# A change to a kernel

A Trainium2 kernel in raw Bass. Each change is traced through the code before it is run; then its result is given, and at the end why.

## The inputs

From the reference program:

~~~python
D_MODEL = 1024
BATCH = 1
SEQ = 1024
DEPTH = 2
DEC_BATCH = 8
DEC_SEQ = 4
PAST_LEN = 512
PAGE_SIZE = 128
N_MIXERS = 2
N_A_LAYERS = (DEPTH + 1) // 2
N_B_LAYERS = DEPTH // 2
N_HEADS = 8
HEAD_DIM = D_MODEL // N_HEADS
N_KV_HEADS = 2
GROUP = N_HEADS // N_KV_HEADS
IDX_HEADS = 8
IDX_DIM = 64
TOPK_MAX = 256
Q_BLOCK = 128
POOL_WINDOWS = (2, 4, 8, 16)
N_POOL_GROUPS = len(POOL_WINDOWS)
POOL_GROUP_DIM = D_MODEL // N_POOL_GROUPS
POOL_STATE = max(POOL_WINDOWS) - 1
D_FF = 4 * D_MODEL
RMS_EPS = 1e-6
Q_W = N_HEADS * HEAD_DIM
KV_W = N_KV_HEADS * HEAD_DIM
QI_W = IDX_HEADS * IDX_DIM
PROJ_SPLITS = (Q_W, Q_W + KV_W, Q_W + 2 * KV_W, Q_W + 2 * KV_W + QI_W, Q_W + 2 * KV_W + QI_W + IDX_DIM)
D_PROJ = Q_W + 2 * KV_W + QI_W + IDX_DIM + IDX_HEADS
kernel_name = 'dsa_pool_hybrid_step'
_drawn_inputs = setup_inputs
def setup_inputs(seed: int = 0) -> dict:
    key = jax.random.key(seed)
    ks = jax.random.split(key, 24)
    f32 = jnp.float32
    n_pages = PAST_LEN // PAGE_SIZE
    n_used = DEC_BATCH * n_pages
    n_pool = n_used + n_used // 4
    def nrm(k, shape, s):
        return jax.random.normal(k, shape, f32) * s
    page_table = jax.random.permutation(ks[6], n_pool)[:n_used].reshape(DEC_BATCH, n_pages).astype(jnp.int32)
    return {
        'x_prompt': nrm(ks[0], (BATCH, SEQ, D_MODEL), 1.0),
        'x_sample': nrm(ks[1], (DEC_BATCH, DEC_SEQ, D_MODEL), 1.0),
        'cache_k': nrm(ks[2], (N_A_LAYERS, n_pool, PAGE_SIZE, N_KV_HEADS, HEAD_DIM), 1.0),
        'cache_v': nrm(ks[3], (N_A_LAYERS, n_pool, PAGE_SIZE, N_KV_HEADS, HEAD_DIM), 1.0),
        'cache_kidx': nrm(ks[4], (N_A_LAYERS, n_pool, PAGE_SIZE, IDX_DIM), 1.0),
        'state_pool': nrm(ks[5], (N_B_LAYERS, DEC_BATCH, POOL_STATE, D_MODEL), 1.0),
        'page_table': page_table,
        'c_prompt': nrm(ks[7], (BATCH, D_MODEL), 1.0),
        'c_sample': nrm(ks[8], (DEC_BATCH, D_MODEL), 1.0),
        'norm_mix_g': 1.0 + nrm(ks[9], (DEPTH, D_MODEL), 0.05),
        'norm_ffn_g': 1.0 + nrm(ks[10], (DEPTH, D_MODEL), 0.05),
        'w_mod': nrm(ks[11], (DEPTH, D_MODEL, 6 * D_MODEL), 0.5 * D_MODEL ** -0.5),
        'b_mod': nrm(ks[12], (DEPTH, 6 * D_MODEL), 0.02),
        'dsa_w_in': nrm(ks[13], (N_A_LAYERS, D_MODEL, D_PROJ), D_MODEL ** -0.5),
        'dsa_w_o': nrm(ks[14], (N_A_LAYERS, N_HEADS * HEAD_DIM, D_MODEL), (N_HEADS * HEAD_DIM) ** -0.5),
        'pool_w': nrm(ks[15], (N_B_LAYERS, N_POOL_GROUPS, POOL_GROUP_DIM, POOL_GROUP_DIM), POOL_GROUP_DIM ** -0.5),
        'pool_scale': 1.0 + nrm(ks[16], (N_B_LAYERS, D_MODEL), 0.1),
        'w_up': nrm(ks[17], (DEPTH, D_MODEL, D_FF), D_MODEL ** -0.5),
        'w_down': nrm(ks[18], (DEPTH, D_FF, D_MODEL), D_FF ** -0.5),
        'final_norm_g': 1.0 + nrm(ks[19], (D_MODEL,), 0.05),
    }
def setup_inputs(seed=0):
    import zlib
    import numpy as np
    out = dict(_drawn_inputs(seed))
    spreads = {}
    factors = {}
    for name, (base, spread) in spreads.items():
        noise = np.random.default_rng([zlib.crc32(name.encode()), seed]).standard_normal(out[name].shape)
        drawn = base * np.exp(spread * noise) if base else spread * noise
        out[name] = __import__('jax').numpy.asarray(drawn.astype(out[name].dtype))
    for name, factor in factors.items():
        out[name] = (out[name] * factor).astype(out[name].dtype)
    return out
~~~

## The kernel

This version passes the check below. Parts that the changes do not touch are left out, as marked.

~~~python
from contextlib import ExitStack
import numpy as np
import concourse.bass as bass
from concourse import mybir
ALU = mybir.AluOpType
ACT = mybir.ActivationFunctionType
F32 = mybir.dt.float32
F32R = mybir.dt.float32r
I32 = mybir.dt.int32
D = 1024
SEQ = 1024
NB = 8
# ... lines 13 to 16 left out
HEADS = 8
HD = 128
KV = 2
GROUP = HEADS // KV
# ... lines 21 to 24 left out
QW, KW, IW = HEADS * HD, KV * HD, IH * ID
EPS = 1e-6
P = 128
KT8 = D // P
NS = NB * DT
ROWS = SEQ + NS
NC = 3
CW = ROWS // NC
LASTP = SEQ - 2 * CW
TILES = SEQ // P
NVEC = 6 * KT8
UNIT = KT8 * P
# ... lines 37 to 46 left out
LATE, EARLY = slice(0, 4), slice(4, 7)
LATE_V, LATE_A, EARLY_A, EARLY_V = [0, 1], [2, 3], [4, 5], 6
SIGNED = slice(2, 6)
# ... lines 50 to 52 left out
AHEAD = 3
FB = 8
U_IN, N_IN = 0, 17
U_Q = 9
U_KIWI = 6
U_O = U_IN + N_IN
U_MLP0 = U_O + 16
# ... lines 60 to 113 left out
def hybrid_step(nc, x_prompt, x_sample, cache_k, cache_v, cache_kidx, state_pool, page_table, c_prompt, c_sample,
# ... lines 115 to 117 left out
    with ctx:
        top = [(nc.sbuf_base + 63) // 64 * 64]
        def at(name, shape, dt, offset):
            assert offset + 4 * int(np.prod(shape[1:])) <= nc.sbuf_usable_end, name
            return nc.alloc_sbuf_tensor_at(name, shape, dt, offset=offset)
        def sb(name, shape, dt=F32):
            offset = top[0]
            top[0] = (offset + 4 * int(np.prod(shape[1:])) + 31) // 32 * 32
            return at(name, shape, dt, offset)
        def region(start):
            here = [start]
            def put(name, shape, dt=F32):
                offset = here[0]
                here[0] = (offset + 4 * int(np.prod(shape[1:])) + 31) // 32 * 32
                return at(name, shape, dt, offset)
# ... lines 133 to 143 left out
        x = sb("x", [P, KT8, ROWS])
        wraw = sb("wraw", [P, 2, UNIT])
        whi = sb("whi", [P, 2, UNIT], F32R)
        wlo = sb("wlo", [P, 2, UNIT], F32R)
        r1 = top[0]
        hhi = sb("hhi", [P, KT8, ROWS], F32R)
# ... lines 150 to 155 stand in the diff
        kiwi = top[0]
        ki2 = sb("ki2", [P, ROWS])
        wi = sb("wi", [P, ROWS])
        vt = at("vt", [P, KV, ROWS], F32, kiwi)
        put = region(r1)
# ... lines 161 to 169 left out
        assert mrow.manual_sbuf_range[1] <= s1
        put = region(s1)
        hf = put("hf", [P, KT8, ROWS])
        n1 = hf.manual_sbuf_range[1]
# ... lines 174 to 181 left out
        put = region(s1)
        hidh = put("hidh", [P, 4, ROWS], F32R)
        hidl = put("hidl", [P, 4, ROWS], F32R)
        assert hidl.manual_sbuf_range[1] <= n1
        put = region(relu.manual_sbuf_range[0])
        hrow = put("hrow", [P, 2, SEQ])
        assert hrow.manual_sbuf_range[1] <= squ.manual_sbuf_range[1]
        put = region(squ.manual_sbuf_range[1])
        band = put("band", [P, B_ALL])
        hrow_p = at("hrow_p", [PS, D], F32, hrow.manual_sbuf_range[0])
        srow = put("srow", [NB * PS, D])
        hrow_s = at("hrow_s", [P, D], F32, hlo.manual_sbuf_range[0] + 7 * 4 * ROWS)
        root_sb = at("root_sb", [P, SEQ], F32, hlo.manual_sbuf_range[0] + 5 * 4 * ROWS)
        tt2 = at("tt2", [P, 2, SEQ], F32, diag.manual_sbuf_range[0])
        assert tt2.manual_sbuf_range[1] <= tt.manual_sbuf_range[1]
        put = region(r1)
        yrow = put("yrow", [P, 4, D])
        put = region(x.manual_sbuf_range[0])
# ... lines 200 to 209 left out
        assert ptb.manual_sbuf_range[1] <= x.manual_sbuf_range[1]
        ki_hi = at("ki_hi", [P, SEQ], F32R, tie.manual_sbuf_range[0])
        ki_lo = at("ki_lo", [P, SEQ], F32R, tie_run.manual_sbuf_range[0])
        junk_a = at("junk_a", [P, SEQ], F32, tie.manual_sbuf_range[0])
        junk_v = at("junk_v", [P, SEQ], F32, tie_run.manual_sbuf_range[0])
        put = region(s1)
        mraw_q = [put(f"mraw_q{i}", [P, KT8, 256]) for i in range(3)]
        mrow_q = put("mrow_q", [P, 2, 256])
        assert mrow_q.manual_sbuf_range[1] <= n1
        put = region(s1)
# ... lines 220 to 224 left out
        assert moved.manual_sbuf_range[1] <= n1
        qa = at("qa", [P, 2, IH // 2, P], F32R, wlo.manual_sbuf_range[0])
        qb = at("qb", [P, 2, IH // 2, P], F32R, qa.manual_sbuf_range[1])
        assert qb.manual_sbuf_range[1] <= wlo.manual_sbuf_range[1]
        mraw_w = [at(f"mraw_w{i}", [P, KT8, 256], F32, t.manual_sbuf_range[0]) for i, t in enumerate((wraw, whi))]
        put = region(qi.manual_sbuf_range[0])
        mraw_i = [put(f"mraw_i{i}", [P, KT8, 256]) for i in range(2)]
        kpg = put("kpg", [P, 2, PAGES, KW])
        assert kpg.manual_sbuf_range[1] <= wi.manual_sbuf_range[1]
        put = region(r1)
        ssm = put("ssm", [P, 2, SL])
        qps = put("qps", [P, NB, KV, HEADS * DT])
# ... lines 237 to 239 left out
        kts = put("kts", [P, 2, KV, PAST])
        assert kts.manual_sbuf_range[1] <= s1
        put = region(kts.manual_sbuf_range[0])
        vn = put("vn", [DT, NB, KW])
        mks = put("mks", [P, 2, SL])
        pts = put("pts", [P, 2, PAGES + 1, P])
        assert pts.manual_sbuf_range[1] <= s1
        put = region(r1)
# ... lines 248 to 254 stand in the diff
        def wide(i):
            return pair[i][:, :, :].rearrange("p a b -> p (a b)")
        ident = cst[:, C_ID:C_ID + P]
        def score_of(t):
# ... lines 259 to 276 left out
        down_ready, down_empty = sem("down_ready"), sem("down_empty")
# ... lines 278 to 308 left out
        p_t, p_copied, pv_ready, pv_empty = sem("p_t"), sem("p_copied"), sem("pv_ready"), sem("pv_empty")
        split_hi, vlo, gated, lo_done = sem("split_hi"), sem("vlo"), sem("gated"), sem("lo_done")
# ... lines 311 to 383 left out
        def raw_count(u):
            return 16 * (u // 2 + 1)
# ... lines 386 to 392 left out
        def split_unit_hi(act, u, slot, landed, free):
            act.wait_ge(raw_in[slot], landed)
            if free is not None:
                act.wait_ge(*free)
            act.activation(whi[:, slot, :], wraw[:, slot, :], ACT.Copy).then_inc(hi_ready, 1)
        def split_unit_lo(pool, u, slot):
            pool.wait_ge(hi_ready, u + 1)
            pool.tensor_tensor(wlo[:, slot, :], wraw[:, slot, :], whi[:, slot, :], ALU.subtract).then_inc(lo_ready, 1)
# ... lines 401 to 404 left out
        def norm_rows(pe, sn):
            def ready(c, k):
# ... lines 407 to 412 left out
            return ready
        def products(pe, out, slot, w, cols, ks, hi, lo, c, ready=None):
            wh = whi[:, slot, :].rearrange("p (k c) -> p k c", c=w)
            wl = wlo[:, slot, :].rearrange("p (k c) -> p k c", c=w)
            r = slice(c * CW, (c + 1) * CW)
            for n, (kw, kr) in enumerate(ks):
                if ready is not None:
                    ready(c, kr)
# ... lines 421 to 425 left out
        def residual(dve, g, c, d, layer, gate, ps=None):
            dve.wait_ge(down_ready, g + 1)
# ... lines 428 to 442 left out
        def residual_end(dve, gate_count, d):
            dve.wait_ge(gated, gate_count)
            xs = x[:, d, SEQ:ROWS]
# ... lines 446 to 455 left out
        def part_cols(n, part):
            return slice(0, TILES + 1) if n not in PHASED else (slice(0, 6), slice(6, TILES + 1))[part]
# ... lines 458 to 481 left out
        ROW0 = [P * t for t in range(TILES)] + [ROWS - P]
        ROW0_PHASED = [0, P, 2 * P, 3 * P, 4 * P, FRONT - P, FRONT, FRONT + P, ROWS - P]
# ... lines 484 to 486 left out
        def norm_tensor(pe, n, part=0):
            cols = part_cols(n, part)
            for t in range(cols.start, cols.stop):
# ... lines 490 to 492 left out
                ins = pe.matmul(stat(n, slice(t, t + 1)), acc_rows[:, r:r + P], cst[:, C_ONE:C_ONE + 1],
# ... lines 494 to 565 left out
        def split_rows_scalar(act, n, layer, shift):
            tb = T_BASE[split_norms[n]]
            for i in range(24):
                if i == 16:
                    act.wait_ge(t_ready, tb + 17)
                    act.activation(hhi[:, :, SEQ:ROWS], ts[:], ACT.Copy).then_inc(hh_ready, 1)
                act.wait_ge(t_ready, tb + i + 1 + i // 16)
                shifted(act, i, layer, shift, hhi).then_inc(hh_ready, 1)
        def split_rows_vector(dve, n, layer, shift):
            sn = split_norms[n]
            base = H_BASE[sn]
            def lower(i):
# ... lines 578 to 581 left out
                dve.scalar_tensor_tensor(out=hlo[:, d, r], in0=tt[:, i % 4, 0:w],
                                         scalar=mod[:, layer, shift + d, 0:1], in1=hhi[:, d, r],
                                         op0=ALU.add, op1=ALU.subtract).then_inc(lo_done, 1)
            norm_diagonals(dve, n)
            for i in range(24):
                if i == 16:
                    sample_scaled(dve, n, layer, shift, ts[:]).then_inc(t_ready, 1)
                    dve.wait_ge(hh_ready, base + 17)
                    dve.tensor_tensor(hlo[:, :, SEQ:ROWS], ts[:], hhi[:, :, SEQ:ROWS],
                                      ALU.subtract).then_inc(hs_done, 1)
# ... lines 592 to 612 left out
        def front_lower(dve, k, layer, shift):
            dve.wait_ge(hh_ready, H_BASE[SN1] + k + 1)
            dve.scalar_tensor_tensor(out=hlo[:, k, 0:FRONT], in0=tt_front[:, k % 2, :],
                                     scalar=mod[:, layer, shift + k, 0:1], in1=hhi[:, k, 0:FRONT],
                                     op0=ALU.add, op1=ALU.subtract).then_inc(lo_done, 1)
        def back_scalar(act, layer, shift):
            act.wait_ge(t_ready, T_BASE[SN1] + KT8 + 1)
            act.activation(hhi[:, :, SEQ:ROWS], ts[:], ACT.Copy).then_inc(hh_ready, 1)
# ... lines 621 to 624 left out
        def back_vector(dve, layer, shift):
            def lower(k):
                dve.wait_ge(hh_ready, H_BASE[SN1] + KT8 + 1 + k + 1)
                dve.scalar_tensor_tensor(out=hlo[:, k, FRONT:SEQ], in0=tt[:, k % 4, 0:BACK],
                                         scalar=mod[:, layer, shift + k, 0:1], in1=hhi[:, k, FRONT:SEQ],
                                         op0=ALU.add, op1=ALU.subtract).then_inc(lo_done, 1)
            sample_scaled(dve, 1, layer, shift, ts[:]).then_inc(t_ready, 1)
            for k in range(KT8):
# ... lines 633 to 637 left out
                if k == 1:
                    dve.wait_ge(hh_ready, H_BASE[SN1] + KT8 + 1)
                    dve.tensor_tensor(hlo[:, :, SEQ:ROWS], ts[:], hhi[:, :, SEQ:ROWS], ALU.subtract).then_inc(hs_done, 1)
# ... lines 641 to 647 left out
        with nc.Block() as block:
# ... lines 649 to 721 left out
            def _(act):
                act.wait_ge(crow_t, 1)
                act.activation(cexp[:], bank(6)[:, 0:72], ACT.Exp, scale=-1.0).then_inc(cexp_done, 1)
                for i in range(TILES + 1):
                    act.wait_ge(xt_ready, i + 1)
                    n = P if i < TILES else NS
                    act.activation(x[:, :, i * P:i * P + n],
                                   wide(i % 2).rearrange("p (k c) -> p k c", k=KT8)[:, :, 0:n],
                                   ACT.Copy).then_inc(xt_done, 1)
# ... lines 731 to 767 left out
        with nc.Block() as block:
            @block.sync
            def _(sp):
# ... lines 771 to 788 left out
                sp.dma_start(v_p[0, 0].rearrange("(i p) g d -> p i (g d)", p=P), vr[:, 0:TILES, :]).then_inc(out_st, 16)
                sp.dma_start(v_s[0].rearrange("b t g d -> (b t) (g d)"), vr[0:NS, TILES, :]).then_inc(vs_st, 16)
# ... lines 791 to 793 left out
            def _(act):
# ... lines 795 to 797 left out
                def rows_of_v(s):
                    act.wait_ge(vt_t, s + 1)
                    g, i = divmod(s, 2)
                    if s < 4:
                        act.activation(vr[:, 4 * i:4 * i + 4, g * P:(g + 1) * P],
                                       bank(6 + s % 2).rearrange("p (i c) -> p i c", i=4), ACT.Copy).then_inc(vr_done, 1)
                    else:
                        g = s - 4
                        act.activation(vr[0:NS, TILES, g * P:(g + 1) * P], bank(6 + s % 2)[0:NS, 0:P],
                                       ACT.Copy).then_inc(vr_done, 1)
                act.dma_start(y_prompt[0].rearrange("(k p) c -> p k c", p=P), x[:, :, 0:SEQ]).then_inc(x_out, 16)
                act.dma_start(spill_s, x[:, :, SEQ:ROWS]).then_inc(x_out, 16)
# ... lines 810 to 826 left out
            def _(pe):
# ... lines 828 to 842 left out
                for u, c in FIRST:
                    products(pe, turn_bank(u, c)[:, 0:CW], u, P, slice(0, P), [(k, k) for k in range(KT8)],
                             hhi, hlo, c, ready=norm_rows(pe, 0)).then_inc(down_ready, 1)
# ... lines 846 to 849 left out
                for u in range(2, U_Q):
# ... lines 851 to 853 left out
                    for c in range(NC):
                        g = G_IN + 3 * u + c
                        pe.wait_ge(down_empty, g - 2)
                        products(pe, bank(3 + c)[0:m, 0:CW], u % 2, P, slice(0, m),
                                 [(k, k) for k in range(KT8)], hhi, hlo, c).then_inc(down_ready, 1)
# ... lines 859 to 871 left out
            def _(dve):
                split_rows_vector(dve, 0, 0, 0)
                for p, (u, c) in enumerate(FIRST):
                    dve.wait_ge(down_ready, p + 1)
                    dve.tensor_copy(vt[:, u, c * CW:(c + 1) * CW],
                                    turn_bank(u, c)[:, 0:CW]).then_inc(down_empty, 1)
                for u in range(2, U_Q):
                    dst = u_in_dst(u, kt, qt, qi)
                    for c in range(NC):
                        g = G_IN + 3 * u + c
                        r = slice(c * CW, (c + 1) * CW)
                        dve.wait_ge(down_ready, g + 1)
# ... lines 884 to 910 left out
        with nc.Block() as block:
            @block.sync
            def _(sp):
                sp.dma_start(ptb[:], page_table.rearrange("b (o n) -> o (b n)", o=1)).then_inc(pt_in, 16)
                sp.dma_start(qit[:], qi[ID:2 * ID, :, SEQ:ROWS]).then_inc(qit_in, 16)
# ... lines 916 to 1035 left out
            def _(act):
                def upper(j):
# ... lines 1038 to 1042 left out
                    act.activation(qa[0:ID, s], qi[0:ID, :, r], ACT.Copy).then_inc(q_upper, 1)
                    act.activation(moved[ID:P, s], qi[ID:P, :, r], ACT.Copy).then_inc(q_upper, 1)
                act.activation(ki_hi[:], ki2[:, 0:SEQ], ACT.Copy).then_inc(ki_upper, 1)
                upper(0)
                def rows_out(i):
                    n = P if i < TILES else NS
                    act.wait_ge(krow_t, i + 1)
                    act.activation(krow[0:n, i, :], bank(6 + i % 2)[0:n, 0:328], ACT.Copy).then_inc(krow_done, 1)
                for i in range(KROW_FIRST):
                    rows_out(i)
                for kind, n in index_steps:
                    if kind == "sample":
                        if n < NB:
# ... lines 1056 to 1058 left out
                            act.activation(kit[:, n % 2, :], bank(6)[0:ID, :], ACT.Copy).then_inc(kit_done, 1)
# ... lines 1060 to 1081 left out
            def _(dve):
                def rest(j):
                    s, t = j % 2, IDX_TILES[j]
                    r = slice(t * P, (t + 1) * P)
                    for half, (upper, dst) in enumerate(((qa, moved), (moved, qb))):
# ... lines 1087 to 1091 left out
                        dve.tensor_tensor(dst[a, s], qi[a, :, r], upper[a, s], ALU.subtract).then_inc(q_rest, 1)
                dve.wait_ge(ki_upper, 1)
                dve.tensor_tensor(ki_lo[:], ki2[:, 0:SEQ], ki_hi[:], ALU.subtract).then_inc(ki_rest, 1)
# ... lines 1095 to 1160 left out
        with nc.Block() as block:
# ... lines 1162 to 1183 left out
            def _(pe):
# ... lines 1185 to 1188 left out
                def product(p):
# ... lines 1190 to 1195 left out
                    products(pe, bank(2 + p % 4)[:, 0:CW], u % 2, P, slice(0, P), [(k, k) for k in range(KT8)],
                             hhi, hlo, c).then_inc(down_ready, 1)
                def sample(b):
# ... lines 1199 to 1207 left out
                    if b >= 1:
# ... lines 1209 to 1211 left out
                        if a == 0:
                            pe.wait_ge(qprep, 8 + 1 + KV)
# ... lines 1214 to 1247 left out
            def _(act):
# ... lines 1249 to 1257 left out
                for n in range(BITS):
# ... lines 1259 to 1266 left out
                    if n >= KTS_BIT and n - KTS_BIT < NB:
# ... lines 1268 to 1271 left out
                        act.activation(kts[:, b % 2, 0, :], bank(6), ACT.Copy).then_inc(kts_done, 1)
            @block.gpsimd
            def _(pool):
                for u in range(U_Q + 2, N_IN):
                    split_unit_lo(pool, u, u % 2)
                pool.wait_ge(down_ready, G_Q + 24)
# ... lines 1278 to 1280 left out
            def _(dve):
# ... lines 1282 to 1303 left out
                def queries_of_samples():
# ... lines 1305 to 1307 left out
                    for g in range(KV):
                        for r in range(GROUP):
                            h = GROUP * g + r
                            ins = dve.tensor_copy(qps[:, :, g, h * DT:(h + 1) * DT],
                                                  qt[:, h, SEQ:ROWS].rearrange("p (b t) -> p b t", t=DT))
# ... lines 1313 to 1330 left out
                for n in range(BITS):
# ... lines 1332 to 1335 left out
                    for p in range(24):
                        if Q_BIT[p] == n - 1:
                            d, c = divmod(p, NC)
                            dve.wait_ge(down_ready, G_Q + p + 1)
                            dve.tensor_copy(qt[:, d, c * CW:(c + 1) * CW],
# ... lines 1341 to 1391 left out
                ch(dve.tensor_tensor(few[:, c], few[:, c], cand_f[:, c], ALU.subtract))
# ... lines 1393 to 1396 left out
        def mask_steps(dve, col):
# ... lines 1398 to 1402 left out
            ch(dve.tensor_scalar(z, z, cand_f[0:r, col:col + 1], sgn[0:r, col:col + 1], ALU.subtract, ALU.mult))
# ... lines 1404 to 1417 left out
            ch(dve.tensor_scalar(z, run, 1.0, -NEG, ALU.subtract, ALU.mult))
# ... lines 1419 to 1423 left out
        with nc.Block() as block:
# ... lines 1425 to 1428 left out
            def _(pe):
# ... lines 1430 to 1452 left out
                def pv(G):
# ... lines 1454 to 1459 left out
                    for n in range(PAGES):
                        for j in range(4):
                            r = slice(32 * j, 32 * j + 32)
                            pe.matmul(bank(G)[r, 0:KW], pts[:, G, n, r], vpg[4 * G + j][:, n, :], start=(n == 0),
                                      stop=False)
                    for j in range(4):
                        r = slice(32 * j, 32 * j + 32)
                        pe.matmul(bank(G)[r, 0:KW], pts[0:DT, G, PAGES, r], vn[:, 4 * G + j, :], start=False,
                                  stop=True).then_inc(spv_done, 1)
                def turn_results(G):
                    pe.wait_ge(srows_done, G + 1)
                    pe.wait_ge(mod_done, m0 + M_REST)
                    for g in range(KV):
# ... lines 1473 to 1488 left out
            def _(act):
# ... lines 1490 to 1493 left out
                for g in range(2):
                    act.wait_ge(spt_t, g + 1)
                    act.activation(pts[:, g, 0:PAGES, :], bank(2 + 2 * g).rearrange("p (n c) -> p n c", n=PAGES),
                                   ACT.Copy).then_inc(spt_done, 1)
                    act.activation(pts[0:DT, g, PAGES, :], bank(3 + 2 * g)[0:DT, 0:P], ACT.Copy).then_inc(spt_done, 1)
                for G in range(2):
                    act.wait_ge(spv_done, 4 * G + 4)
                    act.activation(srows[:, G, :], bank(G)[:, 0:KW], ACT.Copy).then_inc(srows_done, 1)
            @block.vector
            def _(dve):
# ... lines 1504 to 1542 left out
                for G in range(2):
                    dve.wait_ge(sres_t, G + 1)
                    for h in range(HEADS):
                        g = h // GROUP
                        src = bank(6 + G)[:, g * P:(g + 1) * P].rearrange("p (b h t) -> p h b t", h=HEADS, t=DT)
                        r = slice(SEQ + 4 * DT * G, SEQ + 4 * DT * (G + 1))
                        dve.tensor_copy(qt[:, h, r].rearrange("p (b t) -> p b t", t=DT), src[:, h])
        qk_list = [(t, h) for t in range(TILES) for h in range(HEADS)]
        turn_list = [(t, h, a) for t, h in qk_list for a in range((t + 4) // 4)]
        PV_AFTER = AHEAD + GROUP
        with nc.Block() as block:
            @block.sync
            def _(sp):
                for u in range(U_O, U_O + 2):
                    load_unit(sp, u, raw8(u % 2), dsa_w_o[0, :, (u - U_O) * P:(u - U_O + 1) * P].rearrange(
# ... lines 1558 to 1561 left out
            def _(pe):
                def qk(n):
# ... lines 1564 to 1567 left out
                    for s in range((L + 511) // 512):
                        w = min(512, L - 512 * s)
                        ins = pe.matmul(pair[1 + n % 2][:, s, 0:w], qt[:, h, t * P:(t + 1) * P],
                                        kt[:, h // GROUP, 512 * s:512 * s + w], start=True, stop=True)
# ... lines 1572 to 1581 left out
                        ins.then_inc(p_t, 1)
                def pv(m, part):
                    t, g = divmod(m, KV)
                    if part == 0:
                        pe.wait_ge(p_copied, turns_of(GROUP * m + GROUP - 1)[-1][0] + 1)
# ... lines 1587 to 1593 stand in the diff
                N = len(qk_list)
                for n in range(N + PV_AFTER):
                    if n < N:
                        qk(n)
                    if 0 <= n - AHEAD < N:
                        turn(n - AHEAD)
                    if n >= PV_AFTER:
                        pv(*divmod(n - PV_AFTER, GROUP))
            @block.scalar
            def _(act):
                def copies(n):
                    t, h = qk_list[n]
                    for m, a in turns_of(n):
                        act.wait_ge(p_t, m + 1)
                        k = min(4, t + 1 - 4 * a)
# ... lines 1609 to 1627 stand in the diff
                    L = P * (t + 1)
# ... lines 1629 to 1634 stand in the diff
                    dve.wait_ge(exp_done, n + 1)
# ... lines 1636 to 1648 stand in the diff
                        mask = score_of(t) if t in IDX_TILES else causal[:, P - t * P:2 * P]
                        if t + 1 in IDX_TILES[1:]:
                            if h == 0:
                                masking = mask_steps(dve, COL_OF[t + 1])
                            else:
# ... lines 1654 to 1662 left out
                    if 1 <= n <= N:
                        recip(n - 1)
                    if n >= PV_AFTER + GROUP and (n - PV_AFTER) % GROUP == 0:
                        take_pv((n - PV_AFTER) // GROUP - 1)
# ... lines 1667 to 1673 left out
        with nc.Block() as block:
            @block.sync
            def _(sp):
                for j in range(2, 16):
                    load_unit(sp, U_O + j, raw8((U_O + j) % 2), dsa_w_o[0, :, (j % KT8) * P:(j % KT8 + 1) * P].rearrange(
                        "(k p) c -> p k c", p=P))
                for k in range(2):
                    load_unit(sp, U_MLP0 + k, raw8((U_MLP0 + k) % 2), w_up[0, :, k * P:(k + 1) * P].rearrange(
                        "(k p) c -> p k c", p=P))
            @block.scalar
# ... lines 1684 to 1697 stand in the diff
                    if p in O_UNIT_AT:
                        u = U_O + O_UNIT_AT[p]
                        split_unit_hi(act, u, u % 2, raw_count(u), (down_ready, G_O + p + 1))
                    if B0 + 1 <= p < B0 + 5:
                        for k in (2 * (p - B0 - 1), 2 * (p - B0 - 1) + 1):
                            front_shifted(act, k, 0, 24)
                    act.wait_ge(down_empty, G_O + p + 1)
# ... lines 1705 to 1712 stand in the diff
                        split_unit_lo(pool, u, u % 2)
                    if d:
# ... lines 1715 to 1722 stand in the diff
                        pe.wait_ge(hi_ready, u + 1)
                        pe.wait_ge(lo_ready, u + 1)
# ... lines 1725 to 1731 stand in the diff
                        norm_spread(pe, 1, 0)
                norm_tensor(pe, 1, 1)
            @block.vector
            def _(dve):
                def add_up(p):
# ... lines 1737 to 1747 stand in the diff
                norm_diagonals(dve, 1, 0)
                for k in range(KT8):
                    front_scaled(dve, k, 0, 24)
                    if k:
                        front_lower(dve, k - 1, 0, 24)
# ... lines 1753 to 1757 left out
        def mlp_block(layer, u0, g0, gates0):
# ... lines 1759 to 1766 left out
            with nc.Block() as block:
# ... lines 1768 to 1798 left out
                def _(act):
                    def unit(i, k):
                        landed = raw_count(u0 + k)
                        act.wait_ge(raw_in[slot(k)], i * 64 + landed)
                        if k < 2:
                            act.wait_ge(down_ready, i * 24 + (g0 - 6 + 6 * k))
# ... lines 1805 to 1807 left out
                        else:
                            act.wait_ge(down_ready, i * 24 + (g0 + 6 * (k - 5)))
                        act.activation(whi[:, slot(k), :], wraw[:, slot(k), :], ACT.Copy).then_inc(hi_ready, 1)
# ... lines 1811 to 1844 left out
                    for m in range(KT8):
# ... lines 1846 to 1848 left out
                        if n_out == 4:
                            act.wait_ge(sq_ready if m else acc_first, sq_place(n_out, m, 2) + 1 if m else 3 * n_out)
                            act.activation(x[:, m, :], x[:, m, :], ACT.Copy,
                                           scale=gains[:, 32 + m:33 + m]).then_inc(hf_ready, 1)
                @block.gpsimd
                def _(pool):
                    def steps(i, ks):
                        for k in ks:
                            pool.wait_ge(hi_ready, i * 8 + (u0 + k + 1))
                            pool.tensor_tensor(wlo[:, slot(k), :], wraw[:, slot(k), :], whi[:, slot(k), :],
                                               ALU.subtract).then_inc(lo_ready, 1)
# ... lines 1860 to 1865 left out
                def _(pe):
# ... lines 1867 to 1869 left out
                    def steps(i, first):
                        for p, (f, c) in enumerate(order_first if first else order):
# ... lines 1872 to 1877 left out
                            products(pe, up_bank(f, c, first)[:, 0:CW], slot(f), P, slice(0, P),
                                     [(k, k) for k in range(KT8)], hhi, hlo, c,
                                     ready=norm_rows(pe, split_norms[n_in]) if first and p < 6 else None
                                     ).then_inc(up_ready, 1)
                        for m in range(KT8):
                            if m % 2 == 0:
                                weights(i, 4 + m // 2)
                            for c in range(NC):
# ... lines 1886 to 1888 left out
                                products(pe, bank(3 + c)[:, 0:CW], slot(4 + m // 2), 256,
                                         slice((m % 2) * P, (m % 2 + 1) * P), [(k, k) for k in range(4)],
                                         hidh, hidl, c).then_inc(down_ready, 1)
# ... lines 1892 to 1899 left out
                def _(dve):
                    def steps(i, first=False):
                        for p, (f, c) in enumerate(order_first if first else order):
# ... lines 1903 to 1908 left out
                            dve.tensor_tensor(hidl[:, f, c * CW:(c + 1) * CW], squ[:, p % 3, :],
                                              hidh[:, f, c * CW:(c + 1) * CW], ALU.subtract).then_inc(hid_ready, 1)
                        for m in range(KT8):
                            for c in range(NC):
                                if residual_at(i, 24, g0 + 3 * m + c, c, m):
                                    dve.wait_ge(gated, i * 8 + (gates0 + m + 1))
                                    xs = x[:, m, SEQ:ROWS]
# ... lines 1916 to 1931 left out
        with nc.Block() as block:
# ... lines 1933 to 1946 left out
            def _(act):
                def rows_in(d):
# ... lines 1949 to 1951 left out
                    act.activation(hrow[:, d % 2, :], wide(0), ACT.Copy).then_inc(hd_in, 1)
                def upper(d):
                    act.wait_ge(band_mm, d + 1)
                    act.activation(hhi[:, d, 0:SEQ], pooled_in(d), ACT.Copy).then_inc(pooled_hi, 1)
                norm_root(act, 2)
                act.wait_ge(root_mm, ROOT0[2] + TILES + 1)
                act.activation(root_sb[:], wide(3), ACT.Copy).then_inc(root_copied, 1)
                for s in range(KT8 + 5):
# ... lines 1960 to 1963 left out
                    if s == 1:
                        act.wait_ge(hs_t, 1)
                        act.wait_ge(hs_zero, 1)
                        act.activation(hrow_s[0:NS, :], wide(1)[0:NS, :], ACT.Copy).then_inc(hs_in, 1)
                    if s in (2, 3):
                        u = U_POOL + s - 2
                        split_unit_hi(act, u, u % 2, raw_count(u), (down_ready, G_POOL))
                    if s == 3:
                        act.wait_ge(sband_mm, 1)
                        act.activation(hhi[:, :, SEQ:ROWS], bank(4)[:, 0:KT8 * NS].rearrange("p (k c) -> p k c", k=KT8),
                                       ACT.Copy).then_inc(spooled_hi, 1)
# ... lines 1975 to 1978 left out
                    if s == KT8 + 2:
                        act.wait_ge(pstate_t, 1)
                        act.activation(hrow_p[:], wide(0)[0:PS, :], ACT.Copy).then_inc(pstate_done, 1)
# ... lines 1982 to 1986 left out
            def _(pool):
                pool.memset(hrow_s[:], 0.0).then_inc(hs_zero, 1)
                for a in range(2):
                    split_unit_lo(pool, U_POOL + a, (U_POOL + a) % 2)
# ... lines 1991 to 1993 left out
            def _(pe):
# ... lines 1995 to 2001 left out
                def windows(d):
                    pe.wait_ge(hd_in, d + 1)
                    if d == 0:
                        pe.wait_ge(band_in, 16)
                        pe.wait_ge(root_copied, 1)
                    elif d == 1:
# ... lines 2008 to 2014 stand in the diff
                        n = BW if i % 4 < 3 else P
                        h = hrow[:, d % 2, i * P:(i + 1) * P]
                        ins = pe.matmul(o[:, i * P:i * P + n], h, band[:, first:first + n], start=(i == 0),
                                        stop=(i % 4 == 3), skip_group_check=True)
# ... lines 2019 to 2034 left out
                def mixed(d):
                    a = d // 4
                    u = U_POOL + a
                    if d % 4 == 0:
# ... lines 2039 to 2045 stand in the diff
                    for c in range(NC):
                        pe.wait_ge(down_empty, G_POOL + 3 * d + c - 1)
                        products(pe, mixed_in(d, c)[:, 0:CW], u % 2, 256, slice(m * P, (m + 1) * P),
                                 [(2 * gl + k, d // 2 * 2 + k) for k in range(2)], hhi, hlo,
                                 c).then_inc(down_ready, 1)
# ... lines 2051 to 2053 left out
                for k in range(KT8):
                    ins = pe.transpose(wide(1)[0:NS, k * P:(k + 1) * P], hf[:, k, SEQ:ROWS], ident)
# ... lines 2056 to 2073 left out
            def _(dve):
                def lower(d):
                    dve.wait_ge(pooled_hi, d + 1)
                    dve.tensor_tensor(hlo[:, d, 0:SEQ], pooled_in(d), hhi[:, d, 0:SEQ], ALU.subtract).then_inc(vlo, 1)
# ... lines 2078 to 2089 left out
                sample_scaled(dve, 2, 1, 0, hf[:, :, SEQ:ROWS]).then_inc(hs_ready, 1)
                scale(1)
                for s in range(1, KT8 + 2):
# ... lines 2093 to 2099 left out
                    if s == 3:
                        dve.wait_ge(spooled_hi, 1)
                        dve.tensor_tensor(hlo[:, :, SEQ:ROWS], bank(4)[:, 0:KT8 * NS].rearrange("p (k c) -> p k c", k=KT8),
                                          hhi[:, :, SEQ:ROWS], ALU.subtract).then_inc(spooled_lo, 1)
# ... lines 2104 to 2113 left out
        def row_part(i):
            return slice(0, P) if i < TILES else slice(P - NS, P)
        with nc.Block() as block:
# ... lines 2117 to 2126 left out
            def _(dve):
                dve.wait_ge(stat_mm, PART0[4] + 1)
                chain(dve, dve.tensor_scalar(nv[:], stat(4, slice(0, TILES + 1)), EPS, None, ALU.add), "v", vchain)
# ... lines 2130 to 2145 left out
            def _(act):
                norm_root(act, 4)
                act.wait_ge(diag_ready, PART0[4] + 1)
                for i in range(0, TILES + 1, 2):
# ... lines 2150 to 2153 left out
                    act.activation(yrow[r, i % YR, :], turned(i)[r, :], ACT.Copy,
# ... lines 2155 to 2164 left out
def u_in_cols(u):
# ... lines 2166 to 2169 left out
    elif u == U_KIWI:
        c = QW + 2 * KW + IW
        return slice(c, c + ID + IH)
# ... lines 2173 to 2176 left out
    return slice(c, c + P)
def u_in_dst(u, kt, qt, qi):
    if u < 4:
        return kt[:, u - 2, :]
    if u >= U_Q:
        return qt[:, u - U_Q, :]
# ... lines 2183 to 2186 left out
_OUTS = [(1, SEQ, D), (NB, DT, D), (1, 1, SEQ, KV, HD), (1, 1, SEQ, KV, HD), (1, 1, SEQ, ID), (1, 1, PS, D),
         (1, NB, DT, KV, HD), (1, NB, DT, KV, HD), (1, NB, DT, ID), (1, NB, PS, D)]
# ... lines 2189 to 2204 left out
~~~

## The check

Each version is built for the chip and then run in the instruction-level simulator with its race detector on. The run must end, and the outputs must be finite and agree with the reference within bounds. A version can fail by a data race, a semaphore race, a deadlock, NaN or inf, wrong values, a read of memory that it has not written, or a refusal by the build. The simulator fills memory that was never written with NaN and refuses most reads of bytes that still belong to an earlier tile.

## Change 1, to the kernel above

~~~diff
--- before.py
+++ after.py
@@ -150,6 +150,9 @@
         hlo = sb("hlo", [P, KT8, ROWS], F32R)
         s1 = top[0]
         qt = sb("qt", [P, HEADS, ROWS])
+        qth = at("qth", [P, HEADS, ROWS], F32R, s1)
+        qtl = at("qtl", [P, HEADS, ROWS], F32R, hlo.manual_sbuf_range[0])
+        qtw = at("qtw", [P, HEADS, ROWS], F32, hlo.manual_sbuf_range[0])
         kt = sb("kt", [P, KV, ROWS])
         vr = sb("vr", [P, TILES + 1, KW])
         qi = sb("qi", [P, IH // 2, ROWS])
@@ -248,7 +251,7 @@
         ss = put("ss", [P, SR, SEQ])
         causal = put("causal", [P, 2 * P])
         pt = [put("pt0", [P, TILES, GROUP * P]), at("pt1", [P, TILES, GROUP * P], F32, whi.manual_sbuf_range[0])]
-        assert pt[0].manual_sbuf_range[1] <= s1 and pt[1].manual_sbuf_range[1] <= wlo.manual_sbuf_range[1]
+        assert pt[0].manual_sbuf_range[1] <= qtl.manual_sbuf_range[0] and pt[1].manual_sbuf_range[1] <= wlo.manual_sbuf_range[1]
         pair = [ctx.enter_context(nc.psum_tensor(f"pair{i}", [P, 2, 512], F32)) for i in range(4)]
         def bank(i):
             return pair[i // 2][:, i % 2, :]
@@ -1587,7 +1590,7 @@
                         if m >= 2:
                             pe.wait_ge(pv_empty, m - 1)
                     for j in range(part * (t + 1) // GROUP, (part + 1) * (t + 1) // GROUP):
-                        ins = pe.matmul(bank(m % 2), vr[:, j, g * P:(g + 1) * P], pt[m % 2][:, j, :], start=(j == 0),
+                        ins = pe.matmul(bank(m % 2), vr[:, j, g * P:(g + 1) * P], pt[(m + 1) % 2][:, j, :], start=(j == 0),
                                         stop=(j == t))
                     if part == GROUP - 1:
                         ins.then_inc(pv_ready, 1)
@@ -1609,19 +1612,32 @@
                         q = 2 * t + h // GROUP
                         if h % GROUP == 0 and q >= 2:
                             act.wait_ge(pv_ready, q - 1)
-                        act.activation(pt[q % 2][:, 4 * a:4 * a + k, (h % GROUP) * P:(h % GROUP + 1) * P],
+                        act.activation(pt[(q + 1) % 2][:, 4 * a:4 * a + k, (h % GROUP) * P:(h % GROUP + 1) * P],
                                        bank(6 + m % 2)[:, 0:k * P].rearrange("p (j c) -> p j c", j=k),
                                        ACT.Copy).then_inc(p_copied, 1)
+                def take_upper(m):
+                    t, g = divmod(m, KV)
+                    act.wait_ge(pv_ready, m + 1)
+                    act.activation(qth[:, GROUP * g:GROUP * (g + 1), t * P:(t + 1) * P],
+                                   bank(m % 2).rearrange("p (r c) -> p r c", r=GROUP), ACT.Copy).then_inc(split_hi, 1)
+                act.wait_ge(vlo, 1)
+                act.activation(qth[:, :, SEQ:ROWS], qtw[:, :, SEQ:ROWS], ACT.Copy).then_inc(split_hi, 1)
                 N = len(qk_list)
-                for n in range(N + AHEAD):
+                for n in range(N + PV_AFTER + 1):
+                    if AHEAD <= n < N + AHEAD:
+                        copies(n - AHEAD)
+                    if n >= PV_AFTER + GROUP and (n - PV_AFTER) % GROUP == 0:
+                        take_upper((n - PV_AFTER) // GROUP - 1)
+                    if n == N + AHEAD:
+                        act.wait_ge(pv_ready, 2 * TILES - 1)
+                        for u in range(U_O, U_O + 2):
+                            split_unit_hi(act, u, u % 2, raw_count(u), (down_ready, 3 * (U_O - 1)))
                     if n < N:
                         L = P * (qk_list[n][0] + 1)
                         act.wait_ge(neg_done, n + 1)
                         act.activation(ss[:, n % SR, 0:L], ss[:, n % SR, 0:L], ACT.Exp,
                                        bias=small[:, 4 + n % SR:5 + n % SR],
                                        scale=SC_ATT, accum_out=small[:, 8 + n % SR:9 + n % SR]).then_inc(exp_done, 1)
-                    if n >= AHEAD:
-                        copies(n - AHEAD)
             @block.gpsimd
             def _(pool):
                 for n, (t, h) in enumerate(qk_list):
@@ -1629,6 +1645,8 @@
                     pool.wait_ge(rec_done, n + 1)
                     pool.tensor_scalar(ss[:, n % SR, 0:L], ss[:, n % SR, 0:L], small[:, 12 + n % SR:13 + n % SR], None,
                                        ALU.mult).then_inc(prob_done, 1)
+                for u in range(U_O, U_O + 2):
+                    split_unit_lo(pool, u, u % 2)
             @block.vector
             def _(dve):
                 def recip(n):
@@ -1636,13 +1654,18 @@
                     dve.reciprocal(small[:, 12 + n % SR:13 + n % SR], small[:, 8 + n % SR:9 + n % SR]).then_inc(rec_done, 1)
                 def take_pv(m):
                     t, g = divmod(m, KV)
-                    dve.wait_ge(pv_ready, m + 1)
-                    dve.tensor_copy(qt[:, GROUP * g:GROUP * (g + 1), t * P:(t + 1) * P],
-                                    bank(m % 2).rearrange("p (r c) -> p r c", r=GROUP)).then_inc(pv_empty, 1)
+                    dve.wait_ge(split_hi, m + 2)
+                    h, r = slice(GROUP * g, GROUP * (g + 1)), slice(t * P, (t + 1) * P)
+                    dve.tensor_tensor(qtl[:, h, r], bank(m % 2).rearrange("p (r c) -> p r c", r=GROUP), qth[:, h, r],
+                                      ALU.subtract).then_inc(pv_empty, 1)
+                dve.tensor_copy(qtw[:, :, SEQ:ROWS], qt[:, :, SEQ:ROWS]).then_inc(vlo, 1)
                 chain(dve, dve.memset(causal[:, 0:P], 0.0), "v", vchain)
                 chain(dve, dve.tensor_copy(causal[:, P:2 * P], cst[:, C_CM:C_CM + P]), "v", vchain)
                 N = len(qk_list)
                 for n in range(N + PV_AFTER + 1):
+                    if n == 1:
+                        dve.wait_ge(split_hi, 1)
+                        dve.tensor_tensor(qtl[:, :, SEQ:ROWS], qtw[:, :, SEQ:ROWS], qth[:, :, SEQ:ROWS], ALU.subtract)
                     if n < N:
                         t, h = qk_list[n]
                         L = P * (t + 1)
@@ -1684,14 +1707,6 @@
             def _(act):
                 act.dma_start(x[:, :, 0:SEQ], y_prompt[0].rearrange("(k p) c -> p k c", p=P)).then_inc(x_in, 16)
                 act.dma_start(x[:, :, SEQ:ROWS], spill_s).then_inc(x_in, 16)
-                split_unit_hi(act, U_O, U_O % 2, raw_count(U_O), (down_ready, 3 * (U_O - 1)))
-                for i in range(24):
-                    c, k = divmod(i, KT8)
-                    r = slice(c * CW, (c + 1) * CW)
-                    act.activation(hhi[:, k, r], qt[:, k, r], ACT.Copy).then_inc(split_hi, 1)
-                    if i == 7:
-                        u = U_O + 1
-                        split_unit_hi(act, u, u % 2, raw_count(u), (down_ready, 3 * (u - 1)))
                 for p, (d, c) in enumerate(O_TURN):
                     if p == B0 + 1:
                         norm_root(act, 1, 0)
@@ -1705,8 +1720,6 @@
                     square(act, 1, d, c)
             @block.gpsimd
             def _(pool):
-                for u in range(U_O, U_O + 2):
-                    split_unit_lo(pool, u, u % 2)
                 for p, (d, c) in enumerate(O_TURN):
                     if p in O_UNIT_AT and U_O + O_UNIT_AT[p] <= U_MLP0:
                         u = U_O + O_UNIT_AT[p]
@@ -1715,8 +1728,6 @@
                         add_squares(pool, 1, d, (c,))
             @block.tensor
             def _(pe):
-                def row_parts(c, k):
-                    pe.wait_ge(vlo, KT8 * c + k + 1)
                 for p, (d, c) in enumerate(O_TURN):
                     u = U_O + d + (KT8 if c == 2 else 0)
                     if c != 1:
@@ -1725,7 +1736,7 @@
                     if p >= 4:
                         pe.wait_ge(down_empty, G_O + p - 3)
                     products(pe, o_bank(p)[:, 0:CW], u % 2, P, slice(0, P), [(k, k) for k in range(KT8)],
-                             hhi, hlo, c, ready=row_parts if d < 2 else None).then_inc(down_ready, 1)
+                             qth, qtl, c).then_inc(down_ready, 1)
                     if p == B0:
                         norm_tensor(pe, 1, 0)
                     if p == B0 + 1:
@@ -1737,11 +1748,6 @@
                     d, c = O_TURN[p]
                     if residual(dve, G_O + p, c, d, 0, 16, o_bank(p)):
                         residual_end(dve, d + 1, d)
-                for i in range(24):
-                    c, k = divmod(i, KT8)
-                    r = slice(c * CW, (c + 1) * CW)
-                    dve.wait_ge(split_hi, i + 1)
-                    dve.tensor_tensor(hlo[:, k, r], qt[:, k, r], hhi[:, k, r], ALU.subtract).then_inc(vlo, 1)
                 dve.wait_ge(x_in, 32)
                 for p in range(B0 + 1):
                     add_up(p)
@@ -2008,7 +2014,7 @@
                         pe.wait_ge(hs_in, 1)
                     else:
                         pe.wait_ge(pooled_hi, d - 1)
-                        pe.wait_ge(vlo, 24 + d - 1)
+                        pe.wait_ge(vlo, 1 + d - 1)
                     o = pooled_in(d)
                     for i in range(TILES):
                         first = (B_0 if i == 0 else B_G) + BW * (d // 2)
@@ -2039,7 +2045,7 @@
                         pe.wait_ge(hi_ready, u + 1)
                         pe.wait_ge(lo_ready, u + 1)
                     if d % 2 == 0:
-                        pe.wait_ge(vlo, 24 + d + 2)
+                        pe.wait_ge(vlo, 1 + d + 2)
                     if d == 0:
                         pe.wait_ge(spooled_lo, 1)
                     gl, m = divmod(d - 4 * a, 2)
~~~

### Trace

1. Hunks in order.
- (a) New names: `qth` (F32R) at `s1`, the bytes of `qt`; `qtl` (F32R) and `qtw` (F32) at the start of `hlo`.
- (b) The `pt[0]` assert now bounds it by `qtl`'s start.
- (c) `pv` reads `pt[(m + 1) % 2]`.
- (d) `copies` writes `pt[(q + 1) % 2]`. `take_upper` and a sample-column copy appear. The scalar loop runs to `N + PV_AFTER + 1`, with `copies` before Exp and the splits of U_O and U_O+1 at `n == N + AHEAD`.
- (e) The gpsimd lower splits move into the attention block.
- (f) `take_pv` becomes a subtraction into `qtl`, with a sample copy before it and a subtraction at n == 1.
- (g) The output block loses its splits of U_O and U_O+1, both loops of 24 and `row_parts`; `products` reads `qth, qtl`.
- (h) Two `vlo` waits go from base 24 to base 1.

2. Space. `hhi` takes 8·1056·4 = 33792 bytes from `r1`, so `hlo` starts at r1+33792. The attention region is `put = region(r1)`, then `ss`, `causal`, `pt0`. `SR` is in a left-out line, but `small` columns 4+, 8+ and 12+ imply SR ≤ 4. At 4: 16384 + 1024 + 16384 = 33792, equal to the limit, and the assert is `<=`. All sizes are multiples of 32, so no rounding is added. `qth` has `qt`'s size and `qtl`, `qtw` have `hlo`'s.

3. Does anything else live in `hlo` during attention? The block of bits still multiplies by `hhi, hlo`, and the sample block places `ssm` to `kts`, `pts` between `r1` and `s1`. Scores made before those blocks therefore cannot sit in `hlo` and survive. `tie` and `tie_run` also hold `ki_hi`, `ki_lo` while `hlo` is still needed. The temporaries `z` and `run` of `mask_steps` are assigned in left-out lines, a small remainder.

4. Swapped `pt`. `pt[1]` is 16384 bytes, exactly `whi` plus `wlo`. Tile group m = 0 now uses it, m = 15 uses `pt[0]`, and m = 14 is the last user of `pt[1]`. Writer and reader both use +1, so they agree. Reuse at q waits `pv_ready, q - 1`, that is m = q-2, the same slot. First write: q = 0 at scalar n = 3; the last weight units were consumed by products in an earlier block.

Does a block boundary order engines? In the passing code the scalar engine reads `qt` in the output block after the vector engine's `take_pv`, with no wait on `pv_empty`. The sample block's writes to `qt` carry no increment at all. The boundary must order them.

5. Scalar order, as a deadlock question. At scalar n, `copies(n-3)` needs turn(n-3), issued by the tensor engine in its iteration n after qk(n). Turn(n-3) needs prob(n-3), which needs rec(n-3) in vector iteration n-2 and Exp(n-3) from scalar iteration n-3. None needs Exp(n). qk(n) reuses `pair[1 + n % 2]`, last used at n-2; its waits are left out, but vector work of iteration n-2 depends only on Exp up to n-3.

`take_upper(m)` runs at n = 4m+11. The last part of pv(m) is in tensor iteration 7+4m+3 = 4m+10. Its part 0, at 4m+7, needs copies of qk 4m+3, done at scalar 4m+6, and `pv_empty >= m-1`, from `take_pv(m-2)` at vector 4m+3, fed by `take_upper(m-2)` at scalar 4m+3. Every wait points backwards.

Ends: m = 0 at n = 11, m = 7 at 39, m = 15 at 71, and the loop reaches 71. Tensor iterations end at 70 with pv(15, 3). Every trip has its partner.

6. Semaphores. `split_hi`: 1 for samples, then m+2 after `take_upper(m)`; `take_pv` waits `m + 2`. Only the scalar engine increments it. `vlo`: one vector increment before scalar's `wait_ge(vlo, 1)`; both began at 0, since the old loops counted from 1. In the pooling block `lower(d)` brings `vlo` to d+2. `windows(d)` waits d, so lower(d-2); `mixed` waits d+3, so lower(d+1). The old 24-based waits meant exactly those. A further `vlo` wait in a left-out line cannot be excluded, but none is printed.

7. Sample columns. Vector copies `qt` to `qtw`, increments `vlo`; scalar reads `qtw` and overwrites `qt`'s bytes as `qth`, after the vector's read is complete. At n == 1 vector waits `split_hi, 1`, then writes `qtl` over `qtw`, the same element addresses, same 4-byte width. Is in-place unsafe? The Trainium skill's VectorE page warns of partially overlapping operands of a single-source op; here two tensors are read and the overlap is exact, so each element is read before its own write. The missing increment is covered by the block boundary.

8. Prompt columns. qk of tile t read `qt` before pv of m on the same tensor queue, and `take_upper` waits `pv_ready, m + 1`, so `qth` overwrites only consumed queries. Scalar reads bank m%2, vector reads it only after `split_hi`, and tensor is meanwhile in the other bank or waits `pv_empty`: no collision under the PSUM page's bank rule. The subtraction has one PSUM input, and its F32R output goes to SBUF. m over 16 covers 8 tiles × 2 head groups, so `qth` and `qtl` are fully written under those names.

9. Early weight split. At n = 67 scalar waits `pv_ready, 15`: m = 14 finished, so `pt[1]` is dead. Its own last copy was at n = 66, and that one went to `pt[0]`. Units 17 and 18 use slots 1 and 0, with raw counts 144 and 160 loaded by this block's sync engine. The `down_ready` threshold for unit 18 falls from 51 to 48; does unit 16 still hold slot 0? Its products precede pv on the tensor queue and PE completes in order, so `pv_ready` covers it. gpsimd writes `wlo` only after `hi_ready`, inheriting that order.

10. Output block. `products` takes `qth, qtl` with shape [P, 8, 1056], indexed by k and column as before. Without `row_parts`, the boundary of step 4 delivers `take_pv(15)`. The front part writes `hhi`, no longer read here, and `hlo[:, k, 0:FRONT]` after `add_up` up to B0. Columns 704 onward for c = 2 stay intact if FRONT is within two chunks, as the older `hlo` operand already required.

11. `qth` now lives through the whole output block. Does something there write `s1`..`n1`? n1 = s1+33792, the end of `qt`. Printed tenants are `hf`, `hidh`, `hidl`, `mraw_q`, `mrow_q` and `moved`, all of other blocks; the names after `hf` in the same region start at n1, in `kt` and beyond. Where `tt_front` and `ts` are placed is left out.

12. Weighing: no printed line yields a race, a cycle or an unwritten read. The riskiest new access is the split into `whi`/`wlo` over `pt[1]` during attention, closed by `act.wait_ge(pv_ready, 2 * TILES - 1)` with the slot swap. The remaining doubt is an unseen buffer inside `s1`..`n1` or `hlo`. A pass is forecast.

Verdict before the run: it passes the check (chance of passing: 84 in 100).

### Result

The version passed the check. It also gave the right result on a Trainium2 chip.

## Why change 1 passed

A near version deadlocked:

~~~text
DeadlockException: Deadlock detected!
simulate(): machine quiescent with 43 timeline(s) still parked — deadlock:
  core 0 I-12643: parked on SemWait { wait: SyncWait { sync_type: semaphore, id: 246, ant_name: Some("pstate_done"), wait_mode: sem_ge_imm, wait_value: Some(1), wait_reg: None }, receive_overhead_ns: 0 }
  core 0 I-12688: parked on SemWait { wait: SyncWait { sync_type: semaphore, id: 238, ant_name: Some("band_mm"), wait_mode: sem_ge_imm, wait_value: Some(3), wait_reg: None }, receive_overhead_ns: 8 }
[cut]
~~~

From that version to this one:

~~~diff
--- before.py
+++ after.py
@@ -2015,5 +2015,5 @@
                     else:
                         pe.wait_ge(pooled_hi, d - 1)
-                        pe.wait_ge(vlo, 24 + d - 1)
+                        pe.wait_ge(vlo, 1 + d - 1)
                     o = pooled_in(d)
                     for i in range(TILES):
@@ -2046,5 +2046,5 @@
                         pe.wait_ge(lo_ready, u + 1)
                     if d % 2 == 0:
-                        pe.wait_ge(vlo, 24 + d + 2)
+                        pe.wait_ge(vlo, 1 + d + 2)
                     if d == 0:
                         pe.wait_ge(spooled_lo, 1)
~~~

Removing the two loops of 24 also removes 24 increments of `vlo`, a semaphore the later pooling block still waits on. In their place stands one, `dve.tensor_copy(qtw[:, :, SEQ:ROWS], qt[:, :, SEQ:ROWS]).then_inc(vlo, 1)`. The pooling block's `lower(d)` then brings `vlo` to d+2, at most 9.

The changed waits fit that base. `pe.wait_ge(vlo, 1 + d - 1)` asks windows(2) for 2, which `lower(0)` supplies. `pe.wait_ge(vlo, 1 + d + 2)` asks for d+3, which `lower(d + 1)` supplies.

The near version kept 24. There windows(2) waits for 25 and mixed(0) for 26, above the total of 9. Its message fits: I-12688 is parked on `band_mm` at 3, likely the scalar engine's `act.wait_ge(band_mm, d + 1)` with d = 2, since windows(2) never issued. I-12643, parked on `pstate_done`, is likely downstream, because that increment comes at `s == KT8 + 2`. The part of the message shown here does not print the parked `vlo` wait, but the two `vlo` waits are the only lines that differ, so no other cause is left. The rule comes from the code: a wait on a running count must match the increments issued before it.

The trace in hindsight. Step 6 decided it: it counted one earlier `vlo` increment, took `lower(d)` to d+2, and matched windows(d) to `lower(d - 2)` and mixed to `lower(d + 1)`. Those counts recompute. Step 10 says that `hhi` is "no longer read here", which is too broad: `products` no longer reads it, but `front_lower(dve, k - 1, 0, 24)` in the same block still does, behind its own `hh_ready` wait, so the verdict is untouched. Step 2's exact fit (33792 bytes against `qtl`'s start) rested on an inferred SR of 4. Steps 3, 10 and 11 rested on left-out lines: the `mask_steps` temporaries, FRONT, and the places of `tt_front` and `ts`. The simulator pass settles that the build's asserts held and that no overlap showed in the checker's run; the separate chip result shows the right output there.

To carry over. When a change removes or adds increments of a semaphore whose count runs on into later blocks, recount the total and rebase every later wait on it, including those in blocks whose work is otherwise untouched.
